# A change to a kernel

A Trainium2 kernel in raw Bass. Each change is traced through the code before it is run; then its result is given, and at the end why.

## The inputs

From the reference program:

~~~python
D_MODEL = 1024
BATCH = 1
SEQ = 512
DEPTH = 2
DEC_BATCH = 8
DEC_SEQ = 1
PAST_LEN = 1024
PAGE_SIZE = 128
N_HEADS = 16
HEAD_DIM = 64
KV_HEADS_A = 4
KV_HEADS_B = 2
G_A = N_HEADS // KV_HEADS_A
G_B = N_HEADS // KV_HEADS_B
IDX_HEADS = 8
IDX_DIM = 64
TOPK_MAX = 256
WINDOW = 128
Q_BLOCK = 128
N_BUCKETS = 32
MAX_DISTANCE = 128
D_FF = 4 * D_MODEL
ALPHA = (2 * DEPTH) ** 0.25
BETA = (8 * DEPTH) ** -0.25
N_A_LAYERS = (DEPTH + 1) // 2
N_B_LAYERS = DEPTH // 2
LN_EPS = 1e-5
NEG = -1e30
ATTN_SCALE = HEAD_DIM ** -0.5
IDX_SCALE = IDX_HEADS ** -0.5 * IDX_DIM ** -0.5
A_SIZES = [N_HEADS * HEAD_DIM, KV_HEADS_A * HEAD_DIM, KV_HEADS_A * HEAD_DIM, IDX_HEADS * IDX_DIM, IDX_DIM, IDX_HEADS]
A_IN = sum(A_SIZES)
A_SPLIT_POINTS = [int(c) for c in np.cumsum(A_SIZES)[:-1]]
B_SIZES = [N_HEADS * HEAD_DIM, KV_HEADS_B * HEAD_DIM, KV_HEADS_B * HEAD_DIM]
B_IN = sum(B_SIZES)
B_SPLIT_POINTS = [int(c) for c in np.cumsum(B_SIZES)[:-1]]
~~~

The reference program's inputs, by name, type and shape:

~~~text
x_prompt: float32 [1, 512, 1024]
x_sample: float32 [8, 1, 1024]
cache_k: float32 [1, 80, 128, 4, 64]
cache_v: float32 [1, 80, 128, 4, 64]
cache_idx_k: float32 [1, 80, 128, 64]
state_win_k: float32 [1, 8, 128, 2, 64]
state_win_v: float32 [1, 8, 128, 2, 64]
page_table: int32 [8, 8]
rel_bias_table: float32 [32, 16]
a_w_in: float32 [1, 1024, 2120]
a_w_out: float32 [1, 1024, 1024]
a_idx_ln_g: float32 [1, 64]
a_idx_ln_b: float32 [1, 64]
b_w_in: float32 [1, 1024, 1280]
b_w_out: float32 [1, 1024, 1024]
b_sink: float32 [1, 16]
ln1_g: float32 [2, 1024]
ln1_b: float32 [2, 1024]
ln2_g: float32 [2, 1024]
ln2_b: float32 [2, 1024]
mlp_w1: float32 [2, 1024, 4096]
mlp_w2: float32 [2, 4096, 1024]
~~~

## The kernel

This version passes the check below. Parts that the changes do not touch are left out, as marked.

~~~python
from contextlib import ExitStack
import math
import numpy as np
import concourse.bass as bass
from concourse import mybir
F32 = mybir.dt.float32
F32R = mybir.dt.float32r
I32 = mybir.dt.int32
ALU = mybir.AluOpType
ACT = mybir.ActivationFunctionType
AXX = mybir.AxisListType.X
P = 128
D = 1024
KT = D // P
SEQ, DB = 512, 8
TOK = SEQ + DB
TG = TOK // 2
# ... lines 18 to 31 left out
NATW = HD + IDXH + 256
# ... lines 33 to 36 left out
POOL_LO = (8, 16)
LO_SKIP = POOL_LO[1] - POOL_LO[0]
# ... lines 39 to 45 left out
STEP = (128.0 / 2048, 8.0 / 2048, 1.0 / 2048)
SLOT_OF = (2, 3, 4, 5, 6, 7, 8, 9, 12, 13, 14)
IDX_SP = 2
FIRST_TILES = {11: (0, 1, 8), 12: (1, 2, 8), 13: (2, 4, 8), 14: (4, 5, 12), 15: (5, 6, 12)}
# ... lines 50 to 58 stand in the diff
        self.g = SEVEN * layer + c
# ... lines 60 to 74 stand in the diff
    a, b = KV_SPLIT[n]
    return (0, a), (a, b), (b, NPG)
def kv_wait(n):
    mine = [m for m in range(n + 1) if KV_PLACE[m] == KV_PLACE[n]]
# ... lines 79 to 87 left out
        self.steps = []
# ... lines 89 to 130 left out
def digit_steps():
    h = np.tile(np.arange(NH, dtype=np.uint64), DB)
    first = h << 28
    first = np.where(h >= 8, first ^ 0x80000000, first ^ 0xFFFFFFFF)
    first[h == 0] = 0
    cols = [first] + [h << (28 - 4 * r) for r in range(1, DIGITS)]
    steps = np.zeros((P, 16), np.uint32)
# ... lines 138 to 140 left out
    order = np.tile((PAST + 1 - np.arange(PAST + 1, dtype=np.float32)) / 2048, (P, 1))
    return steps.view(np.float32), order.astype(np.float32)
def program(nc, io):
    with ExitStack() as ctx:
        words = [0]
        base = nc.sbuf_base
        usable = nc.sbuf_usable_end
        def place(name, shape, dt=F32, at=None):
            n = int(np.prod(shape[1:]))
            if at is None:
                at = words[0]
                words[0] += (n + 7) // 8 * 8
            off = (base + 31) // 32 * 32 + 4 * at
            assert off + 4 * n <= usable, (name, off + 4 * n, usable)
            return nc.alloc_sbuf_tensor_at(name, shape, dt, offset=off)
        def sem(name):
            return ctx.enter_context(nc.semaphore(name))
        UQ = place("UQ", [P, 14, TOK])
        YA = place("YA", [P, KT, TOK], at=6 * TOK)
# ... lines 160 to 162 left out
        xw = words[0]
# ... lines 164 to 166 left out
        BT = place("BT", [P, NH, 512], at=xw + 16640)
        KVB = place("KVB", [P, 4, NPG, 256], at=xw + 16640)
        hw = words[0]
        HH = place("HH", [P, KT, TOK], F32R)
        HL = place("HL", [P, KT, TOK], F32R)
        IK = place("IK", [P, 4, 1025], at=hw)
        SR = place("SR", [HD, 1025], at=hw + 4104)
# ... lines 174 to 177 left out
        OV = place("OV", [112, 2, 256], at=hw + 4104 + 1032)
        KVI = place("KVI", [P, 2, NPG, 256], at=hw)
        BT0 = place("BT0", [P, NH, P], at=0)
        MK0 = place("MK0", [P, P], F32R, at=hw + 7472)
        DG = place("DG", [P, P], at=hw + 7344)
        PD = place("PD", [P, 1025], at=hw + 4096)
        KW = BT[:, 0:DB, 0:129]
# ... lines 185 to 190 stand in the diff
        rw = words[0]
        RL = place("RL", [P, TOK])
        S32 = place("S32", [P, TOK])
        PTD = place("PTD", [P, NPG, P], at=rw)
        NAT = place("NAT", [P, 5, NATW])
        kw = words[0]
        KID = place("KID", [P, 5, 2, HD])
        KVZ = place("KVZ", [P, NPG, 256], at=kw)
        KIT = place("KIT", [P, TOK])
        DS = place("DS", [P, 1025])
        MSK = place("MSK", [P, 1025], at=rw)
        ww = words[0]
        WN = place("WN", [P, KT, NATW])
        SC = place("SC", [P, 3, 512], at=ww)
# ... lines 205 to 207 left out
        VW = place("VW", [P, DB, P], at=ww)
        QBB = place("QBB", [P, DB * 144], at=ww + 1024)
# ... lines 210 to 212 left out
        PTBB = place("PTBB", [P, 1024], at=kw + 1024)
        PTBC = place("PTBC", [P, 1024], at=rw)
        MP = place("MP", [P, TOK], at=ww + 1024)
        SQQ = place("SQQ", [P, 2, TG], at=ww + 1024)
        SQS = place("SQS", [P, TOK], at=ww + 1544)
        SQA = place("SQA", [P, TOK], at=ww + 2064)
        SQB = place("SQB", [P, TOK], at=rw + TOK)
# ... lines 220 to 237 stand in the diff
        CHS = place("CHS", [NB_, 640], at=11 * TOK - 120)
        TAB = place("TAB", [NB_, 16])
        TREP = place("TREP", [NB_, P])
        LNP = place("LNP", [P, 4, 2, KT])
# ... lines 242 to 244 left out
        WB = place("WB", [HD, P])
# ... lines 246 to 273 left out
        PS = ctx.enter_context(nc.psum_tensor("PS", [P, 8, 512], F32))
# ... lines 275 to 280 left out
        raw_in = [sem("raw_in0"), sem("raw_in1")]
# ... lines 282 to 293 left out
        hi_done = sem("hi_done")
        lo_pool, lo_dve = sem("lo_pool"), sem("lo_dve")
        unit_done = sem("unit_done")
        ev_act, ev_dve = sem("ev_act"), sem("ev_dve")
        relu_done = sem("relu_done")
        hh_done, hl_done = sem("hh_done"), sem("hl_done")
# ... lines 300 to 327 left out
        scaled, x_odd = sem("scaled"), sem("x_odd")
        ys_done = sem("ys_done")
        z_nat, z_qb, bwin = sem("z_nat"), sem("z_qb"), sem("bwin")
# ... lines 331 to 343 stand in the diff
                    KVI[:, pl - 7] if pl < 9 else KVX[:, pl - 9] if pl < 11 else
                    (KVW[:, 0], KVR[3][:], KVZ[:], KVW[:, 1])[pl - 11])
        def page_number(eng, n, pg):
            b = K_ORDER[n] if n < DB else n - DB
            return eng.value_load(PT[0:1, bass.ds(pg + b * NPG, 1)],
                                  min_val=0, max_val=POOL_PAGES - 1)
        def fetch_page(eng, n, pg, page):
            pl = KV_PLACE[n]
            done = kv_sp if eng is nc.sync else kv_pool if eng is nc.gpsimd else kv_act
            cache = io["cacheK"] if n < DB else io["cacheV"]
            dst = kv_place(n)[:, bass.ds(pg, 1), :]
            eng.dma_start(dst.rearrange("p o n -> p (o n)"),
                          cache[bass.ds(page, 1), :, :].rearrange("o p n -> (o p) n")
                          ).then_inc(done[pl], 16)
# ... lines 358 to 389 left out
        block = ctx.enter_context(nc.Block())
# ... lines 391 to 500 left out
            def low_part(u, slot):
                pool.wait_ge(hi_done, u + 1)
                nc.gpsimd.tensor_tensor(WLO[:, slot], WRAW[:, slot], WHI[:, slot].bitcast(F32),
                                        ALU.subtract).then_inc(lo_pool, 1)
# ... lines 505 to 526 left out
        def _(pe):
            def unit(u, slot, hi, lo, waits=None):
                for k in range(KT):
                    if waits and k in waits:
                        waits[k]()
                    for w, parts in ((WHI, (hi, lo)), (WLO, (hi,))):
                        for x in parts:
                            for g in range(2):
                                mm = pe.matmul(PS[:, 2 * slot + g, 0:TG], w[:, slot, k, :],
                                               x[:, k, TG * g:TG * g + TG],
                                               start=(k == 0 and w is WHI and x is hi),
                                               stop=(k == KT - 1 and w is WLO))
                    if u == A_OUT - 1 and k == KT // 2 - 1:
                        mm.then_inc(x_used, 1)
                mm.then_inc(unit_done, 1)
# ... lines 542 to 622 left out
            def mlp(n, base, ev_base):
                hbase = 0 if base == MLP0 else 32
                def two(j, hi, lo, waits=None):
                    for s in range(2):
                        pe.wait_ge(lo_dve, j + (s + base + 1 - LO_SKIP))
                        pe.wait_ge(ev_dve, j + (s + ev_base - 1))
                        unit(None, s, hi, lo, waits if s == 0 else None)
# ... lines 630 to 632 left out
                def hidden_there(c):
                    waits = {k: (lambda k=k: pe.wait_ge(hl_done, c * 8 + (hbase + k + 1)))
                             for k in (5, 6, 7)}
                    waits[0] = lambda: pe.wait_ge(hl_done, c * 8 + (hbase + 5))
                    return waits
                layer = hbase // 32
                def sevens(c):
                    sv = Sevens(base, layer, c)
                    ev = ev_base + 16 * c
                    lower, upper = slice(0, TG), slice(TG, TOK)
                    operand = {A11: (HH[:, 0:4, lower], HL[:, 0:4, lower]),
                               S1: (HH[:, 0:4, upper], HL[:, 0:4, upper]),
                               A12: (HH[:, 4:8, lower], HL[:, 4:8, lower]),
                               S4: (HH[:, 4:8, upper], HL[:, 4:8, upper]),
# ... lines 647 to 677 stand in the diff
                        for k in ks:
                            hidden_block(p, block, k)
                            for w, x, first in ((RNH, hi, True), (RNH, lo, False),
                                                (RNL, hi, False)):
# ... lines 682 to 703 stand in the diff
                    pe.wait_ge(ev_dve, ev_base + 2 + 2 * s)
                    unit(None, s, XH, XL)
                first_half(0, 3)
                sevens(0)
                for c in range(1, SEVEN):
# ... lines 709 to 712 left out
            def prompt_attention(tn, ktile, vtile, between=None, masked=False, ahead=None):
                n0 = tn.n0
                def logits(i):
# ... lines 716 to 734 left out
                    for e, g, at in tn.heads_at(i):
                        r = slice(HD * e, HD * e + HD)
                        at += tn.logits_at(i)
                        mm = pe.matmul(PSF[:, at:at + w],
# ... lines 739 to 742 left out
                def turn(i):
# ... lines 744 to 747 left out
                    for e, g, at in tn.heads_at(i):
                        for o in range(at, at + (hi - lo) * P, P):
                            mm = pe.transpose(PSF[:, 2048 + o:2048 + o + P],
# ... lines 751 to 958 left out
            def sample_b(i):
# ... lines 960 to 977 left out
                if i in FIRST_TILES:
                    if i == min(FIRST_TILES):
                        wait_lo(B_OUT)
                    k0, k1, steps = FIRST_TILES[i]
# ... lines 982 to 1000 left out
        def _(act):
            def high_part(u, slot, static=True):
                if isinstance(u, int):
                    act.wait_ge(raw_in[slot], 16 * (u // 2 + 1))
                    if u >= 2:
                        act.wait_ge(unit_done, u - 1)
                nc.scalar.activation(WHI[:, slot], WRAW[:, slot], ACT.Copy).then_inc(hi_done, 1)
            def banks(slot):
                return PS[:, 2 * slot:2 * slot + 2, 0:TG]
            def mlp(n, base, ev_base, nxt):
                layer = base // MLP1
                def next_unit(u):
                    act.wait_ge(raw_in[u % 2], 16 * (u // 2 + 1))
                    high_part(None, u % 2)
                def rectify(c, m):
                    u = base + 16 * c + m
                    src = quad_banks(m) if c == 0 and m < 4 else banks(m % 2)
                    act.wait_ge(unit_done, u + 1)
                    if m < 6 and not (c == 0 and m < 4) or c == SEVEN:
                        next_unit(u + 2)
                    nc.scalar.activation(RL[:].rearrange("p (g t) -> p g t", g=2),
                                         src, ACT.Relu).then_inc(relu_done, 1)
                    act.wait_ge(ev_dve, ev_base + 16 * c + m + 1)
# ... lines 1024 to 1084 stand in the diff
                def high(u, slot):
                    act.wait_ge(raw_in[u % 2], 16 * (u // 2 + 1))
                    nc.scalar.activation(slot_hi[slot], WRAW[:, u % 2], ACT.Copy
                                         ).then_inc(hi_done, 1)
                def square(out, src):
                    nc.scalar.activation(out, src, ACT.Square).then_inc(sq_done, 1)
                def square_half(g, j):
# ... lines 1092 to 1095 left out
                    else:
                        act.wait_ge(ev_dve, ev + 5 + j)
# ... lines 1098 to 1111 left out
                def odd(g, q):
# ... lines 1113 to 1375 left out
            def sample_b(i):
# ... lines 1377 to 1384 left out
                if i == 13:
                    act.wait_ge(do_mm, 2)
                    for e in range(2):
                        r = slice(HD * e, HD * e + HD)
                        src = PS[r, 1, P:2 * P].rearrange("p (b j) -> p j b", b=DB)
# ... lines 1390 to 1396 left out
        def _(dve):
            V = nc.vector
            count = [0]
            def after(ins):
                count[0] += 1
                ins.then_inc(own, 1)
                dve.wait_ge(own, count[0])
            def low_part(u, slot):
                if isinstance(u, int):
                    dve.wait_ge(hi_done, u + 1)
                V.tensor_tensor(WLO[:, slot], WRAW[:, slot], WHI[:, slot].bitcast(F32),
                                ALU.subtract).then_inc(lo_dve, 1)
            def banks(slot):
                return PS[:, 2 * slot:2 * slot + 2, 0:TG]
            def mlp(n, base, ev_base, nxt):
                sq0 = 0 if base == MLP0 else 32
                layer = sq0 // 32
                halves = (slice(0, TG), slice(TG, TOK))
                def square(c, m, out):
                    src = quad_banks(m) if c == 0 and m < 4 else banks(m % 2)
                    if sq0 + 8 * c + m:
                        dve.wait_ge(hl_done, sq0 + 8 * c + m)
# ... lines 1419 to 1426 stand in the diff
                def next_low(c, m):
# ... lines 1428 to 1578 stand in the diff
                last = nxt == U_END
                def low(u, slot):
                    dve.wait_ge(hi_done, u + 1)
                    V.tensor_tensor(slot_lo[slot], WRAW[:, u % 2], slot_hi[slot].bitcast(F32),
                                    ALU.subtract).then_inc(lo_dve, 1)
                def halves(ap):
                    return ap.rearrange("p (g t) -> p g t", g=2)
                def shift(k0, k1):
                    y = YA[:, k0:k1, :]
                    mp = MP[:].rearrange("p (o t) -> p o t", o=1).broadcast_to([P, k1 - k0, TOK])
                    if residual:
                        ins = V.scalar_tensor_tensor(out=y, in0=X32[:, k0:k1, :],
                                                     scalar=float(ALPHA), in1=mp,
                                                     op0=ALU.mult, op1=ALU.subtract)
                    else:
                        ins = V.tensor_tensor(y, y, mp, ALU.subtract)
# ... lines 1595 to 2038 left out
            def next_low(j):
                if j % 2 == 0 and j <= 10 or j == 17:
                    low_part(B_IN + 5 + min(j, 12) // 2, (min(j, 12) // 2 + 1) % 2)
            qbv = QBB[:].rearrange("p (b x) -> p b x", x=144)
            def sample_b(i):
# ... lines 2044 to 2061 left out
                if i == 15:
                    dve.wait_ge(do_hi, 2)
                    for e in range(2):
                        r = slice(HD * e, HD * e + HD)
                        src = PS[r, 1, P:2 * P].rearrange("p (b j) -> p j b", b=DB)
                        ins = V.tensor_tensor(HL[r, :, SEQ:TOK], src[:, 8 * e:8 * e + 8, :],
# ... lines 2068 to 2073 left out
def w_unit_list(w, cols):
    k = w.shape[0]
    u = w[:, np.concatenate(cols)].reshape(k // P, P, len(cols), P)
    return u.transpose(2, 1, 0, 3).reshape(len(cols), P, (k // P) * P)
def kernel(**inputs):
# ... lines 2079 to 2085 left out
    q_b = [np.concatenate([hcols(h) for h in b_heads(p)]) for p in range(PAIRS)]
    o_k, o_v, o_qi, o_ki, o_wi = 1024, 1280, 1536, 2048, 2112
    tiles = lambda o, n: [ar(o + P * i, o + P * i + P) for i in range(n)]
    parts = [w_unit_list(wa, tiles(o_qi, 4) + tiles(o_k, 2) + q_a),
             w_unit_list(a["a_w_out"][0][np.concatenate(q_a)], tiles(0, 8))]
    def mlp_units(l):
        w1, w2 = a["mlp_w1"][l], a["mlp_w2"][l]
# ... lines 2093 to 2099 stand in the diff
              w_unit_list(a["b_w_out"][0][np.concatenate(q_b)], tiles(0, 8))]
    parts += mlp_units(1) + [np.zeros((2, P, D), np.float32)]
    x = np.concatenate([a["x_prompt"][0], a["x_sample"][:, 0]], axis=0)
    cst, csth = constants()
    hst, order = digit_steps()
# ... lines 2105 to 2151 left out
~~~

## The check

Each version is built for the chip and then run in the instruction-level simulator with its race detector on. The run must end, and the outputs must be finite and agree with the reference within bounds. A version can fail by a data race, a semaphore race, a deadlock, NaN or inf, wrong values, a read of memory that it has not written, or a refusal by the build. The simulator fills memory that was never written with NaN and refuses most reads of bytes that still belong to an earlier tile.

## Change 1, to the kernel above

~~~diff
--- before.py
+++ after.py
@@ -50,9 +50,9 @@
 LAST_SLOTS, FIRST_SLOTS = (2, 3, 0, 1), (4, 5, 2, 3)
 STATIC_UNITS = 14
 SEVEN = CHUNKS - 1
-A11, S1, S3, A12, S4, A22, S2 = range(7)
-OWN = {A11: 1, S1: 2, S3: 3, S4: 4, S2: 5}
-SUMS = {S1: 1, S3: 2, S2: 3, S4: 4}
+A11, A12, S4, A22, S3, S1, S2 = range(7)
+BANK = {A12: 0, S4: 1, A22: 2, S3: 3, S1: 4, S2: 5, A11: 6}
+HOME = (4, 0, 5, 1, 6, 2, 7, 3)
 class Sevens:
     def __init__(self, base, layer, c):
         self.c, self.layer = c, layer
@@ -60,15 +60,15 @@
         self.first = base + 16 * c + 8
     def pair(self, p):
         return 4 * self.g + p
-    def count(self, p, block):
-        return 5 * self.pair(p) + OWN[block]
+    def products(self, p, block):
+        order = (S4, A11, S3, S1, S2) if p == 0 else (A11, S4, S3, S1, S2)
+        return 5 * self.pair(p) + order.index(block) + 1
+    def splits(self, p, block):
+        return 4 * self.pair(p) + {A11: 1, S4: 2, S3: 3, S1: 4, S2: 4}[block]
     def unit(self, p, block):
         return self.first + 2 * p + (block == A22)
-    def bank(self, p, block):
-        return (7 * p + block) % 8
-    def bank_user(self, p, block):
-        n = 7 * p + block - 8
-        return None if n < 0 else (n // 7, n % 7)
+    def slot(self, p, block):
+        return 7 if block == A11 and p % 2 else block
 def kv_pages(n):
     if n == 12:
         return (4, NPG), (4, 4), (0, 4)
@@ -185,6 +185,7 @@
         PBB = place("PBB", [P, 2, 1024], at=0)
         words[0] = xw + 16640 + NH * 512
         WRAW = place("WRAW", [P, 2, KT, P])
+        raw1 = words[0] - KT * P
         KVW = place("KVW", [P, 2, NPG, 256], at=words[0])
         WHI = place("WHI", [P, 2, KT, P], F32R)
         WLO = place("WLO", [P, 2, KT, P], F32R)
@@ -220,18 +221,17 @@
         WQ = place("WQ", [P, 2, KT, P], F32R, at=0)
         WK = place("WK", [P, 2, KT, P], F32R, at=kw)
         WBT = place("WBT", [P, NH, 512], F32R, at=xw + 16640)
-        RNH = place("RNH", [P, 7, 4, P], F32R, at=xw + 16640)
-        RNL = place("RNL", [P, 7, 4, P], F32R, at=xw + 16640 + 7 * 512)
+        RNH = place("RNH", [P, 8, 4, P], F32R, at=xw + 16640)
+        RNL = place("RNL", [P, 8, 4, P], F32R, at=xw + 16640 + 8 * 512)
         HHX = place("HHX", [P, 3, 4, TG], F32R, at=0)
         HLX = place("HLX", [P, 3, 4, TG], F32R, at=14 * TOK)
-        SUM6 = place("SUM6", [P, 4, TG], at=20 * TOK)
-        SUM1 = place("SUM1", [P, 4, TG], at=kw + 1024)
-        SUM7 = place("SUM7", [P, 3, TG], at=xw + 16640 + 14 * 512)
-        LAST7 = place("LAST7", [P, TG], at=ww + 3 * 784)
-        HRAW = [place(f"HRAW{m}", [P, 3, TG], at=ww + 784 * m) for m in range(3)]
-        HRAW.append(place("HRAW3", [P, 3, TG], at=rw + 2 * TOK))
+        SUM1 = place("SUM1", [P, 4, TG], at=20 * TOK)
+        SUM56 = place("SUM56", [P, 4, 2, TG], at=ww)
+        RAW4 = place("RAW4", [P, 4, P], at=ww + 2080)
+        HRAW = place("HRAW", [P, 3, TG], at=rw + 2 * TOK)
         TRAW = place("TRAW", [P, 3, TG], at=rw + 2 * TOK + 784)
-        SRAW = place("SRAW", [P, 2, 4, P], at=kw)
+        SRAW = place("SRAW", [P, 3, 4, P], at=kw)
+        FAR = place("FAR", [P, 2, kw - raw1], at=raw1)
         CST = place("CST", [P, C_END])
         IDR = place("IDR", [P, P], F32R)
         CH = place("CH", [NB_, H_END - 640])
@@ -331,13 +331,14 @@
         vt_mm, vt_ev = sem("vt_mm"), sem("vt_ev")
         own = sem("own")
         blk_hi, blk_lo, s_sum, prod = sem("blk_hi"), sem("blk_lo"), sem("s_sum"), sem("prod")
-        acc, t_raw, ht_done, tl_done = sem("acc"), sem("t_raw"), sem("ht_done"), sem("tl_done")
+        acc, ht_done, tl_done = sem("acc"), sem("ht_done"), sem("tl_done")
+        t_one, t_raw = sem("t_one"), sem("t_raw")
         ya_init, comb, bt_back = sem("ya_init"), sem("comb"), sem("bt_back")
         def wait_product(eng, sv, p, block):
-            if block in OWN:
-                eng.wait_ge(prod, sv.count(p, block))
+            if block in (A12, A22):
+                eng.wait_ge(unit_done, sv.unit(p, block) + 1)
             else:
-                eng.wait_ge(unit_done, sv.unit(p, block) + 1)
+                eng.wait_ge(prod, sv.products(p, block))
         def kv_place(n):
             pl = KV_PLACE[n]
             return (KVB[:, pl] if pl < 4 else KVR[pl - 4][:] if pl < 7 else
@@ -647,31 +648,34 @@
                                S3: (HHX[:, 0], HLX[:, 0]), S2: (HHX[:, 1], HLX[:, 1]),
                                A22: (HHX[:, 2], HLX[:, 2])}
                     def weights_there(p, block):
-                        if block in OWN:
-                            pe.wait_ge(blk_lo, sv.count(p, block))
+                        if block in (A12, A22):
+                            pe.wait_ge(lo_dve, sv.unit(p, A22) + 1 - LO_SKIP)
                         else:
-                            pe.wait_ge(lo_dve, sv.unit(p, block) + 1 - LO_SKIP)
+                            pe.wait_ge(blk_lo, sv.splits(p, block))
                     def bank_there(p, block):
-                        user = sv.bank_user(p, block)
-                        if user is None:
-                            if block in (A11, S3):
-                                pe.wait_ge(ev_dve, ev + (7 if block == A11 else 8))
-                        elif user[1] in OWN and user[1] != S2 or user[1] == A12:
-                            pe.wait_ge(acc, 5 * sv.pair(user[0]) + user[1] + 1)
-                        else:
-                            pe.wait_ge(ev_dve, ev + 8 + 2 * user[0] + (1 if user[1] == A22 else 2))
+                        q = sv.pair(p)
+                        if block in (A12, S4):
+                            pe.wait_ge(ev_dve, ev + 7 + 2 * p)
+                        elif block in (A22, S3):
+                            pe.wait_ge(ev_dve, ev + 8 + 2 * p)
+                        elif block == A11 and p == 0:
+                            pe.wait_ge(ev_dve, ev + 7)
+                            if q:
+                                pe.wait_ge(acc, 2 * q)
+                        elif q:
+                            pe.wait_ge(acc, 2 * q - (block == A11))
                     def hidden_block(p, block, k):
                         if p:
                             return
-                        if block == A11 and k == 0:
-                            pe.wait_ge(hl_done, c * 8 + hbase + 4)
+                        if block in (A11, S1):
+                            pe.wait_ge(hl_done, c * 8 + hbase + 2 * k + 2)
                         elif block in (A12, S4):
-                            pe.wait_ge(hl_done, c * 8 + hbase + 5 + k)
-                        elif block in (S3, A22, S2):
+                            pe.wait_ge(hl_done, c * 8 + hbase + 2 * k + 1)
+                        else:
                             pe.wait_ge(tl_done, 4 * sv.g + k + 1)
                     def product(p, block, ks):
                         hi, lo = operand[block]
-                        at, bank = block, sv.bank(p, block)
+                        at, bank = sv.slot(p, block), BANK[block]
                         if ks[0] == 0:
                             weights_there(p, block)
                             bank_there(p, block)
@@ -682,22 +686,22 @@
                                 mm = pe.matmul(PS[:, bank, 0:TG], w[:, at, k, :], x[:, k, :],
                                                start=(first and k == 0), stop=(k == 3 and w is RNL))
                         if ks[-1] == 3:
-                            mm.then_inc(prod if block in OWN else unit_done, 1)
-                    whole = (0, 1, 2, 3)
-                    for p in range(4):
-                        product(p, A11, whole)
-                        product(p, S1, whole)
-                        if p == 0:
-                            product(p, S3, (0, 1, 2))
-                            product(p, A12, (0, 1, 2))
-                            product(p, S3, (3,))
-                            product(p, A12, (3,))
-                        else:
-                            product(p, S3, whole)
-                            product(p, A12, whole)
-                        product(p, S4, whole)
-                        product(p, A22, whole)
-                        product(p, S2, whole)
+                            mm.then_inc(unit_done if block in (A12, A22) else prod, 1)
+                    whole, three, last = (0, 1, 2, 3), (0, 1, 2), (3,)
+                    product(0, A11, three)
+                    product(0, A12, whole)
+                    product(0, S4, whole)
+                    product(0, A22, three)
+                    product(0, S3, three)
+                    product(0, S1, three)
+                    product(0, A11, last)
+                    product(0, A22, last)
+                    product(0, S3, last)
+                    product(0, S1, last)
+                    product(0, S2, whole)
+                    for p in range(1, 4):
+                        for block in range(7):
+                            product(p, block, whole)
                 first_quad(n, base, ev_base - 8)
                 for s in range(2):
                     wait_lo(base + 4 + s)
@@ -1024,61 +1028,72 @@
                 def hidden(c, m):
                     rectify(c, m)
                     nc.scalar.activation(HH[:, m, :], S32[:], ACT.Copy).then_inc(hh_done, 1)
-                def hidden_sevens(c, m):
-                    g = SEVEN * layer + c
-                    rectify(c, m)
-                    if m < 4:
-                        act.wait_ge(t_raw, 8 * g + m + 1)
-                        nc.scalar.activation(HH[:, m, :].rearrange("p (g t) -> p g t", g=2),
-                                             HRAW[m][:, 0:2, :], ACT.Copy).then_inc(hh_done, 1)
-                    else:
+                def hidden_sevens(c, j):
+                    g, m = SEVEN * layer + c, HOME[j]
+                    rectify(c, j)
+                    if m >= 4:
                         nc.scalar.activation(HH[:, m, :], S32[:], ACT.Copy).then_inc(hh_done, 1)
-                        act.wait_ge(t_raw, 8 * g + m + 1)
-                        nc.scalar.activation(HHX[:, :, m - 4, :], TRAW[:], ACT.Copy
-                                             ).then_inc(ht_done, 1)
+                        return
+                    act.wait_ge(t_one, 4 * g + m + 1)
+                    nc.scalar.activation(HH[:, m, :].rearrange("p (g t) -> p g t", g=2),
+                                         HRAW[:, 0:2, :], ACT.Copy).then_inc(hh_done, 1)
+                    act.wait_ge(t_raw, 4 * g + m + 1)
+                    nc.scalar.activation(HHX[:, :, m, :], TRAW[:], ACT.Copy).then_inc(ht_done, 1)
                 def start_sums(k):
                     act.wait_ge(x_new, 8 * n + 8)
                     act.wait_ge(x_odd, 8 * n + 8)
                     nc.scalar.activation(YA[:, k:k + 2, :], X32[:, k:k + 2, :], ACT.Copy,
                                          scale=float(ALPHA)).then_inc(ya_init, 1)
+                def raw_there(sv, p, block):
+                    u = sv.unit(p, block)
+                    act.wait_ge(raw_in[u % 2], 16 * (u // 2 + 1))
                 def block_high(sv, p, block):
-                    if p:
-                        wait_product(act, sv, p - 1, block)
-                    if block in SUMS:
-                        act.wait_ge(s_sum, 4 * sv.pair(p) + SUMS[block])
-                        src = SRAW[:, (SUMS[block] - 1) % 2]
+                    q, at = sv.pair(p), sv.slot(p, block)
+                    if p and block != A11:
+                        wait_product(act, sv, p - 1, {A12: A22, S1: S2}.get(block, block))
+                    elif p > 1:
+                        wait_product(act, sv, p - 2, A11)
+                    if block == A11:
+                        raw_there(sv, p, A11)
+                        nc.scalar.activation(RNH[:, at], WRAW[:, 0, 0:4], ACT.Copy
+                                             ).then_inc(blk_hi, 1)
+                    elif block == A12:
+                        raw_there(sv, p, A12)
+                        raw_there(sv, p, A22)
+                        nc.scalar.activation(RNH[:, A12:A22 + 1:A22 - A12], WRAW[:, :, 4:8],
+                                             ACT.Copy).then_inc(hi_done, 2)
+                    elif block == S1:
+                        act.wait_ge(s_sum, 3 * q + 2)
+                        nc.scalar.activation(RNH[:, S1:S2 + 1], SRAW[:, 1:3], ACT.Copy
+                                             ).then_inc(blk_hi, 1)
                     else:
-                        u = sv.unit(p, block)
-                        act.wait_ge(raw_in[u % 2], 16 * (u // 2 + 1))
-                        src = WRAW[:, u % 2, 0:4] if block == A11 else WRAW[:, u % 2, 4:8]
-                    nc.scalar.activation(RNH[:, block], src, ACT.Copy
-                                         ).then_inc(blk_hi if block in OWN else hi_done, 1)
+                        act.wait_ge(s_sum, 3 * q + (1 if block == S3 else 3))
+                        nc.scalar.activation(RNH[:, at], SRAW[:, 0] if block == S3 else RAW4[:],
+                                             ACT.Copy).then_inc(blk_hi, 1)
+                for k in range(0, KT, 2):
+                    start_sums(k)
                 for c in range(SEVEN):
                     sv = Sevens(base, layer, c)
-                    for m in range(8):
-                        if m == 6:
+                    for j in range(8):
+                        if j == 6:
                             block_high(sv, 0, A11)
+                        if j == 7:
+                            block_high(sv, 0, A12)
+                            block_high(sv, 0, S4)
+                            block_high(sv, 0, S3)
                             block_high(sv, 0, S1)
-                        if m == 7:
-                            block_high(sv, 0, S3)
-                            block_high(sv, 0, A12)
-                        hidden_sevens(c, m)
-                        if c == 0 and m < 4:
-                            start_sums(2 * m)
-                    for block in (A22, S4, S2):
-                        block_high(sv, 0, block)
+                        hidden_sevens(c, j)
                     for p in range(1, 4):
-                        for block in (A11, S1, A12, S3, A22, S4, S2):
+                        for block in (A11, A12, S4, S3, S1):
                             block_high(sv, p, block)
                     next_unit(base + 16 * c + 16)
                     next_unit(base + 16 * c + 17)
                 for m in range(8):
                     hidden(SEVEN, m)
-                    if m == 4 and layer == 0:
-                        act.wait_ge(comb, 4)
+                    if m == 0 and layer == 0:
                         act.dma_start(BT[:, :, 256:512], bskew[:, :, 127 + 256:127 + 512]
                                       ).then_inc(bt_back, 16)
-                act.wait_ge(comb, 8 * layer + 8)
+                act.wait_ge(comb, 7 * layer + 7)
                 last_units(n + 1, base + 56, ev_base + 56, nxt)
             def last_units(n, b, ev, nxt):
                 last = nxt == U_END
@@ -1419,8 +1434,9 @@
                     dve.wait_ge(relu_done, sq0 + 8 * c + m + 1)
                     V.tensor_tensor(out, RL[:].rearrange("p (g t) -> p g t", g=2),
                                     src, ALU.mult).then_inc(ev_dve, 1)
-                def hidden_low(c, m, src):
-                    dve.wait_ge(hh_done, sq0 + 8 * c + m + 1)
+                def hidden_low(c, j, src):
+                    m = j if c == SEVEN else HOME[j]
+                    dve.wait_ge(hh_done, sq0 + 8 * c + j + 1)
                     V.tensor_tensor(HL[:, m, :].rearrange("p (g t) -> p g t", g=2), src,
                                     HH[:, m, :].bitcast(F32).rearrange("p (g t) -> p g t", g=2),
                                     ALU.subtract).then_inc(hl_done, 1)
@@ -1428,151 +1444,151 @@
                     if m < 6 and not (c == 0 and m < 4) or c == SEVEN:
                         low_part(base + 16 * c + m + 2, m % 2)
                 s32 = S32[:].rearrange("p (g t) -> p g t", g=2)
-                def hidden_sevens(c, m):
-                    g = SEVEN * layer + c
-                    if m < 4:
-                        h = HRAW[m]
-                        square(c, m, h[:, 0:3:2, :])
-                        dve.wait_ge(ev_dve, ev_base + 16 * c + m + 1)
-                        V.tensor_tensor(h[:, 1, :], h[:, 2, :], h[:, 0, :], ALU.subtract
-                                        ).then_inc(t_raw, 1)
-                        hidden_low(c, m, h[:, 0:2, :])
+                def hidden_sevens(c, j, amid=None):
+                    g, m = SEVEN * layer + c, HOME[j]
+                    done = ev_base + 16 * c + j + 1
+                    if m >= 4:
+                        if j >= 2 or g:
+                            dve.wait_ge(t_raw, 4 * g + m - 4)
+                        square(c, j, s32)
+                        dve.wait_ge(ev_dve, done)
+                        hidden_low(c, j, s32)
                         return
-                    h = HRAW[m - 4]
-                    square(c, m, s32)
-                    dve.wait_ge(ev_dve, ev_base + 16 * c + m + 1)
-                    if 4 * g + m - 4:
-                        dve.wait_ge(tl_done, 4 * g + m - 4)
-                    after(V.tensor_tensor(TRAW[:, 0, :], S32[:, halves[1]], h[:, 2, :],
+                    if 4 * g + m:
+                        dve.wait_ge(tl_done, 4 * g + m)
+                    square(c, j, HRAW[:, 0:3:2, :])
+                    dve.wait_ge(ev_dve, done)
+                    V.tensor_tensor(HRAW[:, 1, :], HRAW[:, 2, :], HRAW[:, 0, :], ALU.subtract
+                                    ).then_inc(t_one, 1)
+                    after(V.tensor_tensor(TRAW[:, 0, :], S32[:, halves[1]], HRAW[:, 2, :],
                                           ALU.subtract))
-                    after(V.tensor_tensor(TRAW[:, 1, :], TRAW[:, 0, :], h[:, 0, :], ALU.add))
+                    after(V.tensor_tensor(TRAW[:, 1, :], TRAW[:, 0, :], HRAW[:, 0, :], ALU.add))
                     V.tensor_tensor(TRAW[:, 2, :], S32[:, halves[0]], TRAW[:, 1, :],
                                     ALU.subtract).then_inc(t_raw, 1)
-                    hidden_low(c, m, s32)
-                    dve.wait_ge(ht_done, 4 * g + m - 3)
-                    V.tensor_tensor(HLX[:, :, m - 4, :], TRAW[:], HHX[:, :, m - 4, :].bitcast(F32),
+                    if amid:
+                        amid()
+                    hidden_low(c, j, HRAW[:, 0:2, :])
+                    dve.wait_ge(ht_done, 4 * g + m + 1)
+                    V.tensor_tensor(HLX[:, :, m, :], TRAW[:], HHX[:, :, m, :].bitcast(F32),
                                     ALU.subtract).then_inc(tl_done, 1)
                 def weight_sum(sv, p, block):
                     q = sv.pair(p)
-                    a11, a12 = WRAW[:, 0, 0:4], WRAW[:, 0, 4:8]
-                    a21, a22 = WRAW[:, 1, 0:4], WRAW[:, 1, 4:8]
-                    s12, s34 = SRAW[:, 0], SRAW[:, 1]
-                    if block == S1:
+                    a12, a22 = WRAW[:, 0, 4:8], WRAW[:, 1, 4:8]
+                    if block == S3:
                         u = sv.unit(p, A22)
                         dve.wait_ge(raw_in[u % 2], 16 * (u // 2 + 1))
+                        dve.wait_ge(raw_in[(u - 1) % 2], 16 * ((u - 1) // 2 + 1))
                         if q:
-                            dve.wait_ge(blk_lo, 5 * q)
-                        out, in0, in1, op = s12, a21, a22, ALU.add
-                    elif block == S3:
-                        u = sv.unit(p, A11)
-                        dve.wait_ge(raw_in[u % 2], 16 * (u // 2 + 1))
-                        out, in0, in1, op = s34, a11, a21, ALU.subtract
-                    elif block == S2:
-                        dve.wait_ge(blk_lo, sv.count(p, S1))
-                        out, in0, in1, op = s12, s12, a11, ALU.subtract
+                            dve.wait_ge(blk_lo, 4 * q)
+                        V.tensor_tensor(SRAW[:, 0], WRAW[:, 1, 0:4], WRAW[:, 0, 0:4],
+                                        ALU.subtract).then_inc(s_sum, 1)
+                    elif block == S1:
+                        dve.wait_ge(s_sum, 3 * q + 1)
+                        V.tensor_tensor(SRAW[:, 1:3].rearrange("p s k m -> p s (k m)"),
+                                        FAR[:, :, 0:4 * P],
+                                        a22.rearrange("p (o k) m -> p o (k m)", o=1).broadcast_to(
+                                            [P, 2, 4 * P]), ALU.add).then_inc(s_sum, 1)
                     else:
-                        dve.wait_ge(s_sum, 4 * q + SUMS[S2])
-                        dve.wait_ge(blk_lo, sv.count(p, S3))
-                        out, in0, in1, op = s34, a12, s12, ALU.subtract
-                    V.tensor_tensor(out, in0, in1, op).then_inc(s_sum, 1)
+                        dve.wait_ge(s_sum, 3 * q + 2)
+                        V.tensor_tensor(RAW4[:], a12, SRAW[:, 2], ALU.subtract
+                                        ).then_inc(s_sum, 1)
                 def block_low(sv, p, block):
-                    if block in OWN:
-                        dve.wait_ge(blk_hi, sv.count(p, block))
+                    at = sv.slot(p, block)
+                    if block == A12:
+                        both = slice(A12, A22 + 1, A22 - A12)
+                        dve.wait_ge(hi_done, sv.unit(p, A22) + 1)
+                        V.tensor_tensor(RNL[:, both], WRAW[:, :, 4:8], RNH[:, both].bitcast(F32),
+                                        ALU.subtract).then_inc(lo_dve, 2)
+                        return
+                    dve.wait_ge(blk_hi, sv.splits(p, block))
+                    if block == S1:
+                        at, src = slice(S1, S2 + 1), SRAW[:, 1:3]
                     else:
-                        dve.wait_ge(hi_done, sv.unit(p, block) + 1)
-                    if block in SUMS:
-                        src = SRAW[:, (SUMS[block] - 1) % 2]
+                        src = {A11: WRAW[:, 0, 0:4], S4: RAW4[:], S3: SRAW[:, 0]}[block]
+                    V.tensor_tensor(RNL[:, at], src, RNH[:, at].bitcast(F32), ALU.subtract
+                                    ).then_inc(blk_lo, 1)
+                def take(sv, p, block):
+                    last = {A12: S4, A22: S3, S1: S2}.get(block, block)
+                    wait_product(dve, sv, p, block)
+                    wait_product(dve, sv, p, last)
+                    src = PS[:, BANK[block]:BANK[last] + 1, 0:TG]
+                    if block in (A12, A22):
+                        to = YA[:, 2 * p + (block == A22), :].rearrange("p (g t) -> p g t", g=2)
                     else:
-                        src = WRAW[:, int(block == A22), 0:4] if block == A11 else \
-                            WRAW[:, int(block == A22), 4:8]
-                    V.tensor_tensor(RNL[:, block], src, RNH[:, block].bitcast(F32), ALU.subtract
-                                    ).then_inc(blk_lo if block in OWN else lo_dve, 1)
-                def sums_of(p):
-                    even, odd = YA[:, 2 * p, :], YA[:, 2 * p + 1, :]
-                    return {A11: SUM1[:, p, :], S2: SUM6[:, p, :],
-                            S3: SUM7[:, p, :] if p < 3 else LAST7[:],
-                            A12: even[:, halves[0]], S4: even[:, halves[1]],
-                            A22: odd[:, halves[0]], S1: odd[:, halves[1]]}
-                def take(sv, p, block):
-                    src = PS[:, sv.bank(p, block), 0:TG]
-                    wait_product(dve, sv, p, block)
-                    to = sums_of(p)[block]
-                    if sv.c == 0 and block in (A11, S3, S2):
+                        to = SUM1[:, p:p + 1, :] if block == A11 else SUM56[:, p]
+                    if sv.c == 0 and block in (A11, S1):
                         ins = V.tensor_copy(to, src)
                     else:
                         ins = V.tensor_tensor(to, to, src, ALU.add)
-                    ins.then_inc(ev_dve if block in (A22, S2) else acc, 1)
-                def produce(sv, p, at):
-                    if p == 4:
-                        if at in (-5, -2):
-                            u = base + 16 * sv.c + 16 + (at == -2)
-                            low_part(u, u % 2)
-                    elif at == -6:
-                        block_low(sv, p, A11)
-                    elif at == -5:
-                        weight_sum(sv, p, S1)
-                        weight_sum(sv, p, S3)
-                    elif at == -4:
-                        block_low(sv, p, S1)
-                        weight_sum(sv, p, S2)
-                        block_low(sv, p, S3)
-                    elif at == -3:
-                        weight_sum(sv, p, S4)
-                        block_low(sv, p, A12)
-                    elif at == -2:
-                        block_low(sv, p, A22)
-                    elif at == -1:
-                        block_low(sv, p, S4)
-                    elif at == 0 and p:
-                        block_low(sv, p, S2)
+                    ins.then_inc(ev_dve if block in (A12, A22) else acc, 1)
                 for c in range(SEVEN):
                     sv = Sevens(base, layer, c)
-                    for m in range(8):
-                        next_low(c, m)
-                        if m == 4 and c == 0:
+                    def rest_of_first():
+                        block_low(sv, 0, S3)
+                        block_low(sv, 0, S1)
+                    for j in range(8):
+                        next_low(c, j)
+                        if j == 1 and c == 0:
                             dve.wait_ge(ya_init, 4 * layer + 4)
-                            for p in range(4):
-                                upper = sums_of(p)
-                                ins = V.tensor_tensor(upper[S4], upper[S4], upper[S1],
-                                                      ALU.subtract)
-                            after(ins)
-                        if m == 6:
-                            weight_sum(sv, 0, S1)
+                        if j == 4 and c == 0:
+                            after(V.tensor_tensor(YA[:, 1::2, halves[0]], YA[:, 1::2, halves[0]],
+                                                  YA[:, 1::2, halves[1]], ALU.subtract))
+                        if j == 6:
                             block_low(sv, 0, A11)
                             weight_sum(sv, 0, S3)
-                            block_low(sv, 0, S1)
-                        if m == 7:
-                            weight_sum(sv, 0, S2)
-                            block_low(sv, 0, S3)
+                            weight_sum(sv, 0, S1)
+                        if j == 7:
                             weight_sum(sv, 0, S4)
                             block_low(sv, 0, A12)
-                        hidden_sevens(c, m)
-                    for block in (A22, S4, S2):
-                        block_low(sv, 0, block)
+                            block_low(sv, 0, S4)
+                        hidden_sevens(c, j, rest_of_first if j == 7 else None)
                     for p in range(4):
-                        for block in range(7):
-                            take(sv, p, block)
-                            produce(sv, p, block)
-                            produce(sv, p + 1, block - 7)
+                        more = p < 3
+                        first = base + 16 * c + 16
+                        if p == 0:
+                            block_low(sv, 1, A11)
+                            weight_sum(sv, 1, S3)
+                            weight_sum(sv, 1, S1)
+                            weight_sum(sv, 1, S4)
+                            take(sv, 0, A12)
+                            take(sv, 0, A11)
+                        else:
+                            take(sv, p, A11)
+                            if more:
+                                block_low(sv, p + 1, A11)
+                                weight_sum(sv, p + 1, S3)
+                                weight_sum(sv, p + 1, S1)
+                            else:
+                                low_part(first, 0)
+                            take(sv, p, A12)
+                            if more:
+                                weight_sum(sv, p + 1, S4)
+                            else:
+                                low_part(first + 1, 1)
+                        if more:
+                            block_low(sv, p + 1, A12)
+                        take(sv, p, A22)
+                        if more:
+                            block_low(sv, p + 1, S4)
+                            block_low(sv, p + 1, S3)
+                        take(sv, p, S1)
+                        if more:
+                            block_low(sv, p + 1, S1)
                 for m in range(8):
                     next_low(SEVEN, m)
                     square(SEVEN, m, s32)
                     hidden_low(SEVEN, m, s32)
-                    p = m % 4
-                    to = sums_of(p)
-                    odd = YA[:, 2 * p + 1, :].rearrange("p (g t) -> p g t", g=2)
-                    def twice(ap):
-                        return ap.rearrange("p (o t) -> p o t", o=1).broadcast_to([P, 2, TG])
-                    if m < 4:
-                        after(V.tensor_tensor(to[S4], to[S4], to[S1], ALU.add))
-                        V.tensor_tensor(odd, odd, twice(to[S3]), ALU.add).then_inc(comb, 1)
-                    else:
-                        dve.wait_ge(comb, 8 * layer + m)
-                        after(V.tensor_tensor(to[S2], to[S2], to[A11], ALU.add))
-                        V.tensor_tensor(to[A12], to[A12], to[A11], ALU.add)
-                        V.tensor_tensor(to[S4], to[S4], to[S2], ALU.add)
-                        V.tensor_tensor(odd, odd, twice(to[S2]), ALU.add).then_inc(comb, 1)
-                dve.wait_ge(comb, 8 * layer + 8)
+                    y11, y12 = YA[:, 0::2, halves[0]], YA[:, 0::2, halves[1]]
+                    y21, y22 = YA[:, 1::2, halves[0]], YA[:, 1::2, halves[1]]
+                    sum5, sum6 = SUM56[:, :, 0, :], SUM56[:, :, 1, :]
+                    steps = ((sum6, SUM1[:]), (y11, SUM1[:]), (y21, y22), (sum5, sum6),
+                             (y21, sum6), (y12, sum5), (y22, sum5))
+                    if m < len(steps):
+                        if m:
+                            dve.wait_ge(comb, 7 * layer + m)
+                        to, more = steps[m]
+                        V.tensor_tensor(to, to, more, ALU.add).then_inc(comb, 1)
+                dve.wait_ge(comb, 7 * layer + 7)
                 dve.wait_ge(hl_done, sq0 + 32)
                 last_units(n, base + 56, ev_base + 56, False, nxt)
             def last_units(n, b, ev, residual, nxt):
@@ -2093,7 +2109,10 @@
         out = []
         for c in range(CHUNKS):
             out.append(w_unit_list(w1, tiles(D * c, 8)))
-            out.append(w_unit_list(w2[D * c:D * c + D], tiles(0, 8)))
+            rows = tiles(0, 8)
+            if c < SEVEN:
+                rows = [rows[HOME.index(k)] for k in range(KT)]
+            out.append(w_unit_list(w2[D * c:D * c + D][np.concatenate(rows)], tiles(0, 8)))
         return out
     parts += mlp_units(0)
     parts += [w_unit_list(wb, tiles(1024, 2) + q_b),
~~~

### Trace

1. The diff, in order.
   - Block numbering, `BANK`, `HOME`, and the counters `products`, `splits` and `slot` change.
   - Placement: `raw1`, `FAR`, 8-slot `RNH`/`RNL`, `SUM1` at 20*TOK, `SUM56` and `RAW4` at ww, one `HRAW`, 3-part `SRAW`.
   - Semaphore `t_one` is new; `wait_product` follows the new counters.
   - PE: new waits, bank map and block order.
   - ACT: `hidden_sevens` by `HOME`, `start_sums` moved ahead, paired splits, `bt_back` at m == 0.
   - DVE: new sums, splits, paired `take`, seven combining steps.
   - Host: rows of w2 permuted.

2. Row order. `HOME` = (4,0,5,1,6,2,7,3), so unit j=0 lands in k=4, j=1 in k=0 and j=7 in k=3. The host puts tile `HOME.index(k)` at row tile k: k=0 gets tile 1, k=4 gets tile 0, k=3 gets tile 7. They agree. Chunk SEVEN keeps plain order on both sides, through `if c < SEVEN` on the host and `j if c == SEVEN` in the DVE's `hidden_low`.

3. Do the `prod` counts match the PE order? For p=0 the products ending on k=3 are A12, S4, A11, A22, S3, S1, S2. A12 and A22 go to `unit_done`; the rest give S4=1, A11=2, S3=3, S1=4, S2=5, which is the tuple for p == 0. For p=1 `range(7)` gives A11=6, S4=7, S3=8, S1=9, S2=10, again the tuple. Splits on ACT and DVE both run A11, (A12), S4, S3, S1, giving `blk_*` 1, 2, 3, 4. S2 shares S1's count because one instruction splits both. This closes.

4. Hidden waits. A11 with k=0 needs m=0, which is j=1, so `hl_done` 2: `2 * k + 2`. A12 with k=0 needs j=0, count 1: `2 * k + 1`. At k=3 these are 8 and 7. `tl_done` rises once per m<4. The first round puts k=3 of A11, A22, S3 and S1 last. At j=7 the DVE needs the split of A12 and A22, which has no sum, splits whose sums were made at j=6, and S4's just above, and ACT's four `block_high` calls precede `rectify(c, 7)`. No cycle appears.

5. Banks. Units 6 and 7 leave banks 0-1 and 2-3 at `ev+7` and `ev+8`. At p=1, A12 waits `ev+9`, the increment of the first A12 take; A22 waits `ev+10`. S1 waits `acc >= 2q`, which is the S1 take of pair q-1. A11 waits 2q-1, the A11 take of pair q-1; with p=0 it waits 2q. At p=3, q=3 the values are 6 and 5. Each bank is freed by its own take. A two-bank read such as `PS[:, 4:6, 0:TG]` waits for both S1 and S2, and PE then writes other banks only. The paired banks do not collide.

6. Hidden buffers. Can the single `HRAW` be overwritten early? m=1 waits `tl_done >= 1`, posted after `hidden_low` and TRAW used m=0. S32 for the next even j waits `t_raw`, posted by the last reader. ACT's copies are covered by `hh_done` and `ht_done`. This closes.

7. Weight slots. A11 alternates slots 0 and 7; ACT at p=2 waits for p=0's A11 product before rewriting slot 0. A12, as a pair, waits A22 of p-1, and the pair S1/S2 waits S2, both later on PE. RNH plus RNL is 8192 words, exactly BT's 16*512. The early `bt_back` DMA follows `rectify(SEVEN, 0)`, whose `unit_done` comes after all sevens products on PE; nothing else of the sums remains in BT.

8. `FAR` starts at WRAW slot 1 with a row pitch of `kw - raw1`, so row 0 is a21 and row 1 is `SRAW[:, 0]`. The S1 sum waits `s_sum` 3q+1, the write of `SRAW[:, 0]`. The Trainium skill's SBUF page takes partitions from dim 0 and later steps inside the partition, which this view obeys. `SRAW` needs 1536 words before ww, and KID, KIT and DS alone give 640+520+1032 = 2192. `SUM56` and `RAW4` end at ww+2592, inside WN's 2624 words if NATW is 328. The bytes are sound.

9. Algebra of the weights. The removed code had S1 = a21+a22, S3 = a11-a21, S2 = S1-a11, S4 = a12-S2. The new first sum is `V.tensor_tensor(SRAW[:, 0], WRAW[:, 1, 0:4], WRAW[:, 0, 0:4], ALU.subtract)`, that is a21-a11. The FAR sum then gives a21+a22 = S1 and (a21-a11)+a22 = S2, both right; RAW4 gives a12-S2, right. But `SRAW[:, 0]` is also the source of the S3 split, so block S3 now holds the negative of the old one. Is that sign undone elsewhere?

10. Candidates for the undoing.
    - The hidden side is `TRAW[:, 0] = S32 upper - HRAW[:, 2]` = b22-b12, the same as before. TRAW 1 is b22-b12+b11, TRAW 2 is b21 minus that.
    - ACT splits S3 with `ACT.Copy` and no scale, and DVE's low part is source minus high.
    - `take` uses `ALU.add` into `YA[:, 2p+1]`, S3 in the upper half.
    - The steps end in `tensor_tensor(to, to, more, ALU.add)` for all seven.

    Nothing negates it.

11. The output by hand, seeds aside. Write P1..P7 for A11·b11, A12·b21, S4·b22, A22·TRAW2, S1·T1, S2·T2 and (a11-a21)(b22-b12). The steps give y11 = P1+P2, y12 = P3+P1+P6+P5, y22 = -P7+P1+P6+P5 and y21 = P4-P7+P1+P6. The product needs +P7 in the last two. Test with a21=1, b12=1 and the rest 0: P5 = 1, P6 = 1·(-1) = -1, true P7 = (-1)(-1) = 1. The required y22 is 1; the new code gives -1-1+1 = -1. The seed is not to blame: y21 starts as y21-y22, and the third step adds y22 back, restoring the seed.

12. Size of the error: both odd-tile halves are off by 2·(a21-a11)(b22-b12), for every p, in all seven-product chunks of both layers. Each is a full half-contraction of real weights and hidden values, far above rounding, and stays finite through the normalisation.

13. Weighing. Counters, banks, buffer reuse and aliases close on the printed lines; the omitted lines for weight loads and `first_half` show no certain fault. The sign of S3 is wrong on every schedule. The forecast is a run that ends with finite, wrong outputs.

Verdict before the run: it gives wrong values (chance of passing: 6 in 100).

### Result

The version read memory that it had not written, or went out of bounds.

~~~text
RuntimeError: Attempt to read data for sbuf tensor FAR_120 (id: 77) accessed memory that's potentially conflicting with
  - WRAW_77 (line 155, 
~~~

## Trying a fix

The message, cut after `line 155,`, says that a read through `FAR_120` met bytes belonging to `WRAW_77`. `FAR` starts at `raw1`, which is `WRAW` slot 1, and only the S1 `weight_sum` names it, as an input. Nothing writes through `FAR`: the weight loads fill `WRAW`, and the S3 sum fills `SRAW[:, 0]`. The line placing `FAR` set this off; step 8 checked addresses, not ownership. The repair must read each block through its owning tensor. Two sums do so, and the second posts the one `s_sum` count, so all totals stay. Moving the tensors into one allocation would disturb the layout. Steps 9 to 11 also hold: `SRAW[:, 0]` is a21-a11 while every later step adds. Reversing it, and subtracting it from a22, mends S3 and preserves S2.

~~~diff
--- before.py
+++ after.py
@@ -186,5 +186,4 @@
         words[0] = xw + 16640 + NH * 512
         WRAW = place("WRAW", [P, 2, KT, P])
-        raw1 = words[0] - KT * P
         KVW = place("KVW", [P, 2, NPG, 256], at=words[0])
         WHI = place("WHI", [P, 2, KT, P], F32R)
@@ -232,5 +231,4 @@
         TRAW = place("TRAW", [P, 3, TG], at=rw + 2 * TOK + 784)
         SRAW = place("SRAW", [P, 3, 4, P], at=kw)
-        FAR = place("FAR", [P, 2, kw - raw1], at=raw1)
         CST = place("CST", [P, C_END])
         IDR = place("IDR", [P, P], F32R)
@@ -1481,12 +1479,11 @@
                         if q:
                             dve.wait_ge(blk_lo, 4 * q)
-                        V.tensor_tensor(SRAW[:, 0], WRAW[:, 1, 0:4], WRAW[:, 0, 0:4],
+                        V.tensor_tensor(SRAW[:, 0], WRAW[:, 0, 0:4], WRAW[:, 1, 0:4],
                                         ALU.subtract).then_inc(s_sum, 1)
                     elif block == S1:
                         dve.wait_ge(s_sum, 3 * q + 1)
-                        V.tensor_tensor(SRAW[:, 1:3].rearrange("p s k m -> p s (k m)"),
-                                        FAR[:, :, 0:4 * P],
-                                        a22.rearrange("p (o k) m -> p o (k m)", o=1).broadcast_to(
-                                            [P, 2, 4 * P]), ALU.add).then_inc(s_sum, 1)
+                        V.tensor_tensor(SRAW[:, 1], WRAW[:, 1, 0:4], a22, ALU.add)
+                        V.tensor_tensor(SRAW[:, 2], a22, SRAW[:, 0], ALU.subtract
+                                        ).then_inc(s_sum, 1)
                     else:
                         dve.wait_ge(s_sum, 3 * q + 2)
~~~

No instruction reads through `FAR` any more. The new first sum posts no count, but the second follows it on the same queue, so `s_sum` at 3q+2 covers both, and the A12 split that releases `WRAW` still follows all raw reads. S3, S1, S2 and S4 equal the old formulas. The risk lies in what the stop hid: the earlier `start_sums` over `YA`, and left-out waits that may count on `comb` or on the old block counts. The printed counts close, so a pass is favoured. Chance of passing: 77 in 100.

The patched version passed the check.

The pass confirms that the refused read is gone. The patched version was not run on a chip. For the read, the patch only satisfies the check: the sums take the same bytes, now through the tensors that own them. The reversed difference changes the program and mends the sign. The patch gives up the single paired sum for S1 and S2, which are two instructions again, with `s_sum` counts unchanged. The sign hunks were not tested alone; the pass shows only that the outputs are right with a11-a21. That the A12 split releases `WRAW` was a guess at left-out load lines.

## Why change 1 failed

The rule is the stated check: most reads are refused where the bytes still belong to another tile, a VectorE `tensor_tensor`'s inputs among them. Before the change the sums read `WRAW` and `SRAW` each under its own name. The sign has a rule of its own: a product whose factor is negated needs one more negation, in its other factor or as a subtraction in the sums, and the printed lines have none.

On a chip this access would likely give the intended bytes (not run). The `raw_in` and `s_sum` waits order it, and the Trainium skill's SBUF page makes a later dim an element step along the partition, running on into the next allocation. Only the checker objects to the alias; the separate sign fault would still spoil the result.

The trace in hindsight. Step 8 went wrong. It examined the pitch of `FAR`, the wait at `s_sum` 3q+1 and the space, and closed with "The bytes are sound". It never asked under which name those bytes were written. Searching the diff for a writer through `FAR` would have settled the case.

Steps 9 to 12 found, by the arithmetic of the printed lines, a sign fault whose effect on the outputs the failing run never reached. The patched version reverses the first sum together with the mend of the read, so its pass agrees with that finding but does not isolate it. Step 13 ranked the numerical error first, though it could show only once a run ended, while the refused read comes in the first chunk. Its statement that the aliases close repeats the error of step 8. Steps 3, 5 and 7, on the counts, banks and weight slots, hold.

To carry over. When a change adds an alias tensor that spans several others and is only read, check for each byte which name wrote it last, not just address and order. A checker that tracks ownership by tensor stops there before any wrong value can be compared.
